# A change to a kernel

A Trainium2 kernel in raw Bass. Each change is traced through the code before it is run; then its result is given, and at the end why.

## The inputs

From the reference program:

~~~python
D_MODEL = 1024
BATCH = 1
SEQ = 512
DEPTH = 2
N_MIXERS = 4
EXPAND = 2
D_INNER = EXPAND * D_MODEL
NORM_EPS = 1e-6
ROPE_THETA = 10000.0
Q_BLOCK = 128
A_HEADS = 16
A_HEAD_DIM = D_INNER // A_HEADS
A_IDX_HEADS = 16
A_IDX_DIM = 64
A_TOPK_MAX = 256
A_SPLITS = (A_HEADS * A_HEAD_DIM, A_HEAD_DIM, A_HEAD_DIM, A_IDX_HEADS * A_IDX_DIM, A_IDX_DIM, A_IDX_HEADS, D_INNER)
B_HEADS = 16
B_HEAD_DIM = D_INNER // B_HEADS
B_CONFIGS = ((128, 1), (512, 4), (2048, 16))
C_HEADS = 8
C_QK_DIM = D_MODEL // C_HEADS
C_V_DIM = D_INNER // C_HEADS
C_CHUNK = 128
C_SPLITS = (C_HEADS * C_QK_DIM, C_HEADS * C_QK_DIM, D_INNER, D_INNER)
D_HEADS = 16
D_K_DIM = D_INNER // D_HEADS
D_V_DIM = D_INNER // D_HEADS
D_CHUNK = 64
kernel_name = "hybrid_dsa_dilated_retnet_hgrn2_trunk"
_drawn_inputs = setup_inputs
def setup_inputs(seed: int = 0) -> dict:
    key = jax.random.key(seed)
    ks = jax.random.split(key, 13)
    a_cols = sum(A_SPLITS)
    c_cols = sum(C_SPLITS)
    na, nb_, nc, nd = (_n_layers_of(m) for m in range(N_MIXERS))
    def w(k, shape, fan_in):
        return jax.random.normal(k, shape, jnp.float32) * (fan_in ** -0.5)
    return {
        "x": jax.random.normal(ks[0], (BATCH, SEQ, D_MODEL), jnp.float32),
        "norm_g": 1.0 + 0.02 * jax.random.normal(ks[1], (DEPTH, D_MODEL), jnp.float32),
        "final_g": 1.0 + 0.02 * jax.random.normal(ks[2], (D_MODEL,), jnp.float32),
        "a_w_in": w(ks[3], (na, D_MODEL, a_cols), D_MODEL),
        "a_w_out": w(ks[4], (na, D_INNER, D_MODEL), D_INNER),
        "b_w_in": w(ks[5], (nb_, D_MODEL, 4 * D_INNER), D_MODEL),
        "b_w_out": w(ks[6], (nb_, D_INNER, D_MODEL), D_INNER),
        "c_w_in": w(ks[7], (nc, D_MODEL, c_cols), D_MODEL),
        "c_w_out": w(ks[8], (nc, D_INNER, D_MODEL), D_INNER),
        "d_w_in": w(ks[9], (nd, D_MODEL, 4 * D_INNER), D_MODEL),
        "d_w_out": w(ks[10], (nd, D_INNER, D_MODEL), D_INNER),
        "hgrn_lb_logits": 0.5 * jax.random.normal(ks[11], (DEPTH, D_INNER), jnp.float32),
    }
def setup_inputs(seed=0):
    import zlib
    import numpy as np
    out = dict(_drawn_inputs(seed))
    spreads = {}
    factors = {'norm_g': 4.63, 'final_g': 2.786}
    for name, (base, spread) in spreads.items():
        noise = np.random.default_rng([zlib.crc32(name.encode()), seed]).standard_normal(out[name].shape)
        drawn = base * np.exp(spread * noise) if base else spread * noise
        out[name] = __import__('jax').numpy.asarray(drawn.astype(out[name].dtype))
    for name, factor in factors.items():
        out[name] = (out[name] * factor).astype(out[name].dtype)
    return out
~~~

## The kernel

This version passes the check below. Parts that the changes do not touch are left out, as marked.

~~~python
from contextlib import ExitStack
import numpy as np
import concourse.bass as bass
from concourse import mybir
F32 = mybir.dt.float32
F32R = mybir.dt.float32r
ALU = mybir.AluOpType
ACT = mybir.ActivationFunctionType
P = 128
D_MODEL, SEQ, D_INNER = 1024, 512, 2048
KT = D_MODEL // P
QB = SEQ // P
HEADS, HEAD_DIM = 16, 128
IDX_HEADS, IDX_DIM = 16, 64
IDX_TILES = IDX_HEADS * IDX_DIM // P
TOP_K = min(256, SEQ // 4)
NORM_EPS = 1e-6
SCALE = HEAD_DIM ** -0.5
IDX_SCALE = IDX_HEADS ** -0.5 * IDX_DIM ** -0.5
NEG = -3e38
CAUSAL, CHOSEN = -1e38, -2e38
CONFIGS = ((128, 1), (512, 4), (2048, 16))
OFF = [P * i * (i + 1) // 2 for i in range(QB)]
COLS = P * QB * (QB + 1) // 2
T_OFF = [0, SEQ, SEQ + 3 * P, SEQ + 5 * P]
LATE_GATES = 2
EARLY_GATES = HEADS - LATE_GATES
VALUES_BEHIND = 3
G_IK = 0
G_AT = IDX_DIM + IDX_HEADS
G_IQ = [1, 2, 3, 6, 7, 8, 9, 10]
G_V, G_K = 5, 11
G_Z = [4] + list(range(12, 12 + EARLY_GATES - 2))
G_Q = [G_Z[-1] + 1] + list(range(G_Z[-1] + 3, G_Z[-1] + 2 + HEADS + LATE_GATES))
G_Z += [G_Q[0] + 1] + G_Q[HEADS:]
G_OUT = [G_Q[-1] + 1, 0]
G_B = G_OUT[0] + HEADS
G_OUT[1] = G_B + 4 * HEADS
TILES = G_OUT[1] + HEADS
SLOTS = 4
AHEAD = 3
N_B = G_OUT[0]
PROJECTIONS = N_B + 4 * HEADS
BANK = [n % 2 for n in range(PROJECTIONS)]
BANK[2:6] = [3, 0, 4, 1]
BANK[N_B:] = [(0, 1, 6, 7)[i % 4] for i in range(4 * HEADS)]
TURN = [BANK[:n].count(BANK[n]) for n in range(PROJECTIONS)]
GROUP = 4
GROUPS_OF_HEADS = HEADS // GROUP
QUARTERS = 4
HALF = D_MODEL // 2
def second_tiles():
    order = [("q", 0), ("k", 0), ("v", 0, 0), ("v", 0, 1)]
    for p in range(GROUPS_OF_HEADS):
        h = GROUP * p
        order += [("v", p, 2), ("v", p, 3), ("q", h + 1), ("k", h + 1), ("q", h + 2), ("k", h + 2), ("z", h), ("z", h + 1),
                  ("z", h + 2), ("z", h + 3), ("q", h + 3), ("k", h + 3)]
        if p < GROUPS_OF_HEADS - 1:
            order += [("v", p + 1, 0), ("v", p + 1, 1), ("q", h + GROUP), ("k", h + GROUP)]
    return {name: G_B + i for i, name in enumerate(order)}
def second_ends():
    ends = []
    for p in range(GROUPS_OF_HEADS):
        h = GROUP * p
        ends += [("q", h), ("k", h), ("q", h + 1), ("k", h + 1)] + [("v", p, i) for i in range(QUARTERS)]
        ends += [("q", h + 2), ("k", h + 2), ("z", h), ("z", h + 1), ("q", h + 3), ("k", h + 3), ("z", h + 2), ("z", h + 3)]
    return {name: G_B + 1 + i for i, name in enumerate(ends)}
def second_uses():
    uses = []
    for p in range(GROUPS_OF_HEADS):
        h = GROUP * p
        uses += [("q", h), ("k", h), ("block", p, 0), ("block", p, 1), ("q", h + 1), ("k", h + 1), ("block", p, 2),
                 ("block", p, 3), ("q", h + 2), ("k", h + 2), ("z", h), ("z", h + 1), ("q", h + 3), ("k", h + 3),
                 ("z", h + 2), ("z", h + 3)]
    return {name: N_B + i for i, name in enumerate(uses)}
G_OF, ENDS, USES = second_tiles(), second_ends(), second_uses()
NAME_OF = {g: name for name, g in G_OF.items()}
OUT_SLOT, SPARE_SLOT, TABLE_SLOT = SLOTS, SLOTS + 1, SLOTS + 2
def second_slots():
    slots, before = {}, {}
# ... lines 81 to 93 left out
SLOT_OF, HELD_BY = second_slots()
def done_at(g):
    return ENDS[NAME_OF[g]] if g in NAME_OF else g + 1
H_GAP = {2: 2, 3: 3, 4: 4, 6: 7, 7: 8, 8: 9, 10: 12, 11: 13, 12: 14}
H_END = {0: (0, 1), 4: (5, 6), 8: (10, 11), 12: (15,)}
R_IQ, R_K = 1, 1 + IDX_TILES
R_Q = R_K + 1
R_B = R_Q + HEADS
assert TOP_K == P == 8 * HEADS and T_OFF[-1] + P == COLS
ALL = slice(0, SEQ)
CHOOSING = slice(TOP_K, SEQ)
M_ORDER = (0, 1, 2, 3, 4, 6, 7, 5)
ENDING = 3
FEATURES = D_MODEL // 2
S_BANK, T_BANK = 2, 5
SPREAD_BANK = 3
SCORE_BLOCKS, FREE_BLOCKS = (2, 3, 4), (1, 0)
BEGUN = 3
LEAD = 3
FILL, FILL_BEHIND = ((0, 2), (0, 3), (0, 4)), ((1, 2), (1, 3))
WARM, WARM_BANK = 10, 7
IQ_STEPS = range(3, IDX_TILES)
VECTOR_HEADS = range(HEADS, 2 * HEADS - 1)
CUT = T_OFF[2]
GROUPS = (((0, 1, 0, 1),), ((0, 2, 1, 3),), ((0, 2, 2, 3), (2, 1, 7, 1)), ((0, 2, 3, 3), (2, 2, 8, 1)))
def turned_before(n):
    by_vector = sum(x in VECTOR_HEADS for x in range(n))
    return n - by_vector, by_vector
def last_bank(n):
    return T_BANK + 2 if n < HEADS else BANK[USES[("k", 0)]]
def n_of(g):
    return g if g < G_OUT[0] else USES[NAME_OF[g]]
def build(nc, xT, x_rows, last_gains, weights, rope_tables, dilated_bias, causal_bias, ident_in, out):
    with ExitStack() as ctx:
        def sb(name, shape, dt=F32):
            return ctx.enter_context(nc.sbuf_tensor(name, shape, dt))
        def sem(name):
            return ctx.enter_context(nc.semaphore(name))
        ps = ctx.enter_context(nc.psum_tensor("ps", [P, 8, SEQ], F32))
# ... lines 133 to 174 left out
        o_los = [o_lo[:, 0, :], o_lo[:, 1, :], k_lo, v_lo[:, :]]
        ik = sb("ik", [P, 2, SEQ], F32R)
        score = sb("score", [P, COLS - P])
        def over(name, at, size):
            return nc.alloc_sbuf_tensor_at(name, [P, size], F32R, offset=at)
        row = 4 * SEQ
        fourth_hi, fourth_lo = over("fourth_hi", square_at, SEQ), over("fourth_lo", cos_at, SEQ)
        value_hi = [q_hi[:, 0, :], q_hi[:, 1, :], ik[:, 0, :], fourth_hi[:, :]]
        value_lo = [q_lo[:, 0, :], q_lo[:, 1, :], ik[:, 1, :], fourth_lo[:, :]]
        spare_hi, spare_lo = over("spare_hi", gated_at + 12 * row, D_MODEL), over("spare_lo", gated_at + 14 * row, D_MODEL)
        late_hi, late_lo = over("late_hi", table_at, D_MODEL), over("late_lo", table_at + 2 * row, D_MODEL)
# ... lines 186 to 226 left out
        u_hi_ready, u_lo_ready = sem("u_hi_ready"), sem("u_lo_ready")
        ik_lo_ready = sem("ik_lo_ready")
        first_ready = sem("first_ready")
        inv_turned_ready, diagonal_ready, spread_done = (
# ... lines 231 to 236 left out
        rotated_ready, sin_ready, cos_ready = sem("rotated_ready"), sem("sin_ready"), sem("cos_ready")
        rope_hi_ready, rope_lo_ready = sem("rope_hi_ready"), sem("rope_lo_ready")
        iwT_ready, iw_turned, iw_ready = sem("iwT_ready"), sem("iw_turned"), sem("iw_ready")
        idx_done, rel_ready, score_ready = sem("idx_done"), sem("rel_ready"), sem("score_ready")
# ... lines 241 to 258 left out
        def rotated_at(r):
            if r <= R_IQ or r in (R_K, R_B):
                return rotated_ready, {R_K: R_IQ + 2, R_B: R_IQ + 3}.get(r, r + 1)
            head, part = divmod(r - R_B, 2)
            n = n_of(G_IQ[r - R_IQ] if r < R_K else G_Q[r - R_Q] if r < R_B else G_OF[("qk"[part], head)])
            return bank_read[BANK[n]], TURN[n] + 1
        first, rest = slice(0, P), slice(P, D_MODEL // 2)
        def landed(g):
            return 16 * (g // 2 + (g % 2 or g < 2))
        def hi_count(g):
            return g + 4
        def lo_count(g):
            return g - 2
        def slot_of(g):
            return SLOT_OF[g] if g >= G_B else g % SLOTS
        def wait_for_tile(eng, g):
            if g < 3:
                eng.wait_ge(early_lo_ready, 4 + g)
            else:
                eng.wait_ge(w_lo_ready, lo_count(g))
# ... lines 279 to 281 left out
            def load_tile(g):
                if g >= 2:
                    wait_for_tile(sp, 0 if g == 4 else g - 2)
                sp.dma_start(w_raw[:, g % 2, :], weights[g]).then_inc(w_landed[g % 2], 16)
            def load_rows(i):
                sp.dma_start(rows[:, 2 * i:2 * i + 2, :], x_rows[i]).then_inc(rows_landed[i], 16)
            def load_half(g, part, landed):
                sp.dma_start(w_raw[:, g, part], weights[g][:, part]).then_inc(landed, 16)
            def load_x(m):
                sp.dma_start(h[:, m, :], xT[m * P:(m + 1) * P, :]).then_inc(x_landed[m], 16)
# ... lines 292 to 323 left out
        def _(pe):
            def sum_squares():
                pe.wait_ge(squares_added, KT - 1)
                for i in range(QB):
                    last = pe.matmul(ps[:, S_BANK, i:i + 1], square_sum[:, i * P:(i + 1) * P], ones[:, 0:1],
                                     start=(i == 0), stop=(i == QB - 1))
                last.then_inc(sum_done, 1)
            def spread(bank, diagonals):
                pe.wait_ge(diagonal_ready, diagonals)
                pe.wait_ge(ones_r_ready, 1)
                pe.matmul(ps[:, bank, :], ones_r[:, :], diag_hi, start=True, stop=False)
                pe.matmul(ps[:, bank, :], ones_r[:, :], diag_lo, start=False, stop=True).then_inc(spread_done, 1)
            def step(g, at, tokens=ALL):
                k = M_ORDER[at]
                blk = slice(k * P, (k + 1) * P)
                out, high, low = ps[:, BANK[n_of(g)], tokens], his[slot_of(g)][:, blk], los[slot_of(g)][:, blk]
                pe.matmul(out, high, u_hi[:, k, tokens], start=(at == 0), stop=False)
                pe.matmul(out, high, u_lo[:, k, tokens], start=False, stop=False)
                last = pe.matmul(out, low, u_hi[:, k, tokens], start=False, stop=(at == KT - 1))
                if at == KT - 1:
                    last.then_inc(tile_done, 1)
            def project(g, part=range(KT), tokens=ALL, u_after=None):
                n = n_of(g)
                if 0 in part:
                    if TURN[n]:
                        pe.wait_ge(bank_read[BANK[n]], TURN[n])
                    wait_for_tile(pe, g)
                for at in part:
                    if u_after is not None:
                        pe.wait_ge(u_lo_ready, u_after + at + 1)
                    step(g, at, tokens)
            def values(p, quarter, blocks, halves=range(2)):
                g = G_OF[("v", p, quarter)]
                if 0 in halves:
                    wait_for_tile(pe, g)
                for j in blocks:
                    n, tokens = USES[("block", p, j)], slice(j * P, (j + 1) * P)
                    out = ps[:, BANK[n], :]
                    if quarter == 0 and 0 in halves:
                        pe.wait_ge(bank_read[BANK[n]], TURN[n])
                    for half in halves:
                        at, cols = 2 * quarter + half, slice(half * HALF, (half + 1) * HALF)
                        k, high, low = M_ORDER[at], his[slot_of(g)][:, cols], los[slot_of(g)][:, cols]
                        pe.matmul(out, u_hi[:, k, tokens], high, start=(at == 0), stop=False)
                        pe.matmul(out, u_hi[:, k, tokens], low, start=False, stop=False)
                        last = pe.matmul(out, u_lo[:, k, tokens], high, start=False, stop=(at == KT - 1))
                return last
            def first_values(p):
                for quarter in range(QUARTERS):
                    last = values(p, quarter, (0, 1))
                last.then_inc(values_done, 1)
            def last_values(p):
                values(p, 0, (2, 3)).then_inc(tile_done, 1)
                values(p, 1, (2, 3)).then_inc(tile_done, 1)
                values(p, 2, (2,))
                values(p, 3, (2,)).then_inc(values_done, 1)
                values(p, 2, (3,)).then_inc(tile_done, 1)
                values(p, 3, (3,)).then_inc(tile_done, 1)
            def turn_iw():
                pe.wait_ge(iwT_ready, 1)
                pe.wait_ge(ident_landed, 16)
                for i in range(1, QB):
                    last = pe.transpose(ps[:, T_BANK, (i - 1) * IDX_HEADS:i * IDX_HEADS],
                                        iwT[:, i * P:(i + 1) * P], ident[0:IDX_HEADS, 0:IDX_HEADS])
                last.then_inc(iw_turned, 1)
            def index_scores(t):
                pe.wait_ge(rope_lo_ready, t + R_IQ + 1)
                if t == 0:
                    pe.wait_ge(rstd_ready, 1)
                    pe.wait_ge(iw_ready, 1)
                    pe.wait_ge(bank_read[3], 1)
                    pe.wait_ge(bank_read[4], 1)
                for s, head in enumerate((first_head, second_head)):
                    for kk, i in enumerate((3, 2, 1)):
                        if t:
                            pe.wait_ge(score_ready, 6 * (t - 1) + 3 * s + kk + 1)
                        out = ps[:, (S_BANK, T_BANK)[s] + i - 1, 0:(i + 1) * P]
                        qs, ks = slice(i * P, (i + 1) * P), slice(0, (i + 1) * P)
                        pe.matmul(out, head[:, t % 2, qs], ik[:, 0, ks], start=True, stop=False)
                        pe.matmul(out, head[:, t % 2, qs], ik[:, 1, ks], start=False, stop=True).then_inc(idx_done, 1)
            def turn_v(g):
                n = n_of(g)
                pe.wait_ge(bank_read[BANK[n]], TURN[n] + 1)
                for j in range(QB):
                    last = pe.transpose(ps[:, T_BANK + 1, j * P:(j + 1) * P], v_f[:, j * P:(j + 1) * P], ident[:, :])
                last.then_inc(v_turned, 1)
            def scores(n, hi, lo, r):
                pe.wait_ge(rope_lo_ready, r + 1)
                if n:
                    pe.wait_ge(scores_read, n * QB - QB + 2)
                pe.matmul(ps[:, S_BANK, 2 * P:4 * P], hi[:, 0:P], k_both[:, :, 0:P], start=True, stop=False)
                pe.matmul(ps[:, S_BANK, 2 * P:3 * P], lo[:, 0:P], k_hi[:, 0:P], start=False, stop=True)
                for i in range(1, QB):
                    if n:
                        pe.wait_ge(scores_read, n * QB - QB + i + 1)
                    out = ps[:, S_BANK + i - 1, 0:(i + 1) * P]
                    qs, ks = slice(i * P, (i + 1) * P), slice(0, (i + 1) * P)
                    pe.matmul(out, hi[:, qs], k_hi[:, ks], start=True, stop=False)
                    pe.matmul(out, hi[:, qs], k_lo[:, ks], start=False, stop=False)
                    pe.matmul(out, lo[:, qs], k_hi[:, ks], start=False, stop=True).then_inc(scores_done, 1)
            def turn_probs(n):
                pe.wait_ge(probs_ready, n * QB + QB)
                if n:
                    pe.wait_ge(gated_ready, n)
                for b, js in enumerate(((0,), (1,), (2, 3))):
                    for j in js:
                        for i in range(j, QB):
                            at = T_OFF[j] - T_OFF[js[0]] + (i - j) * P
                            src = OFF[i] + j * P
                            last = pe.transpose(ps[:, T_BANK + b, at:at + P], probs[:, src:src + P], ident[:, :])
                    last.then_inc(probs_turned, 1)
            def last_key_block(n, high, low):
                cols = slice(T_OFF[QB - 1], COLS)
                out = ps[:, last_bank(n), 0:2 * P]
                pe.matmul(out, high, pT_both[:, :, cols], start=True, stop=False)
                return pe.matmul(out[:, 0:P], low, pT_hi[:, cols], start=False, stop=True)
            def output_of_group(n):
                pe.wait_ge(gated_ready, n)
                p, head = divmod(n - HEADS, GROUP)
                cols_of = slice(head * P, (head + 1) * P)
                number = turned_before(n)[1]
                for j in range(QB - 1):
                    if head == 0:
                        x = USES[("block", p, j)]
                        pe.wait_ge(bank_read[BANK[x]], TURN[x] + 1)
                    pe.wait_ge(turned_lo_ready, 2 * number + (1 if T_OFF[j] < CUT else 2))
                    out = ps[:, T_BANK, j * P:SEQ]
                    cols = slice(T_OFF[j], T_OFF[j] + SEQ - j * P)
# ... lines 452 to 480 left out
            def out_block(t, m, first, final):
                g = G_OUT[0] + t
                blk = slice(m * P, (m + 1) * P)
                out, hi, lo = ps[:, m, :], o_his[t % 4], o_los[t % 4]
                pe.matmul(out, w_hi[:, g % SLOTS, blk], hi, start=first, stop=False)
                pe.matmul(out, w_hi[:, g % SLOTS, blk], lo, start=False, stop=False)
                return pe.matmul(out, w_lo[:, g % SLOTS, blk], hi, start=False, stop=final)
            def rows_block(t, bank, first, final):
                g = G_OUT[1] + t
                i, f = divmod(M_ORDER.index(bank), 2)
                tokens, features = slice(i * P, (i + 1) * P), slice(f * FEATURES, (f + 1) * FEATURES)
                out, hi, lo = ps[:, bank, :], o_his[t % 4], o_los[t % 4]
                pe.matmul(out, hi[:, tokens], w_hi[:, g % SLOTS, features], start=first, stop=False)
                pe.matmul(out, lo[:, tokens], w_hi[:, g % SLOTS, features], start=False, stop=False)
                return pe.matmul(out, hi[:, tokens], w_lo[:, g % SLOTS, features], start=False, stop=final)
            def wait_for_head(layer, t):
                wait_for_tile(pe, G_OUT[layer] + t)
                pe.wait_ge(o_lo_ready, layer * HEADS + t + 1)
# ... lines 499 to 521 left out
            def begin_first(blocks):
                for t, m in blocks:
                    wait_for_head(0, t)
                    if t == 0:
                        pe.wait_ge(scores_read, HEADS * QB)
                        if m in bank_read:
                            pe.wait_ge(bank_read[m], BANK[0:N_B].count(m))
                    out_block(t, m, t == 0, False)
# ... lines 530 to 579 left out
            def begin_blocks(t, blocks):
                wait_for_head(1, t)
                for m in blocks:
                    rows_block(t, m, t == 0, False)
# ... lines 584 to 608 left out
            def high_step(g, at, tokens, hi, lo):
                k = M_ORDER[at]
                blk = slice(k * P, (k + 1) * P)
                out = ps[:, BANK[n_of(g)], tokens]
                pe.wait_ge(w_hi_ready, hi)
                pe.matmul(out, w_hi[:, g % SLOTS, blk], u_hi[:, k, tokens], start=(at == 0), stop=False)
                pe.wait_ge(early_lo_ready, lo)
                pe.matmul(out, w_lo[:, g % SLOTS, blk], u_hi[:, k, tokens], start=False, stop=False)
            def low_step(g, at, tokens):
                k = M_ORDER[at]
                blk = slice(k * P, (k + 1) * P)
                last = pe.matmul(ps[:, BANK[n_of(g)], tokens], w_hi[:, g % SLOTS, blk], u_lo[:, k, tokens],
                                 start=False, stop=(at == KT - 1))
                if at == KT - 1:
                    last.then_inc(tile_done, 1)
# ... lines 624 to 680 left out
        def _(act):
            def split_w(g):
                act.wait_ge(w_landed[g % 2], landed(g))
                if g >= G_B:
                    act.wait_ge(tile_done, done_at(HELD_BY[g]))
                elif g >= SLOTS:
                    act.wait_ge(tile_done, g - SLOTS + 1)
                act.activation(his[slot_of(g)], w_raw[:, g % 2, :], ACT.Copy).then_inc(w_hi_ready, 1)
            def split_u(layer, m):
                act.activation(u_hi[:, m, :], h[:, m, :], ACT.Copy,
                               scale=gain[:, layer * KT + m:layer * KT + m + 1]).then_inc(u_hi_ready, 1)
            def norm():
                for at, m in enumerate(M_ORDER):
                    act.wait_ge(residual_ready, at + 1)
                    split_u(1, m)
                    act.activation(square[:, at, :], h[:, m, :], ACT.Square).then_inc(squares_ready, 1)
            def square_part(at):
                act.wait_ge(residual_ready, KT + at + 1)
                act.activation(out_squares[:, at, :], out_parts[:, at, :], ACT.Square,
                               accum_out=last_sums[:, at:at + 1]).then_inc(squares_ready, 1)
            def last_root(i):
                act.wait_ge(squares_ready, KT + 2 * i + 2)
                act.wait_ge(root_bias_ready, i + 1)
                act.activation(root_turned[:, i:i + 1], last_sums[:, 2 * i + 1:2 * i + 2], ACT.Sqrt, scale=1.0 / D_MODEL,
                               bias=root_bias[:, i:i + 1]).then_inc(root_ready, 1)
            def scale_part(at):
                act.wait_ge(rows_gained, at + 1)
                act.wait_ge(inv_turned_ready, 2 + at // 2 + 1)
                act.activation(out_parts[:, at, :], out_parts[:, at, :], ACT.Copy,
                               scale=inv_turned[:, at // 2:at // 2 + 1]).then_inc(rows_scaled, 1)
            def last_norm():
# ... lines 712 to 724 left out
            def square_rows(i):
                act.wait_ge(rows_landed[i], 16)
                act.activation(rows[:, 2 * i:2 * i + 2, :], rows[:, 2 * i:2 * i + 2, :], ACT.Square,
                               accum_out=row_sums[:, i:i + 1]).then_inc(rows_summed, 1)
            def root(out, sums):
                act.activation(out, sums, ACT.Sqrt, scale=1.0 / D_MODEL, bias=eps[:, 0:1]).then_inc(root_ready, 1)
            def rope_hi(r, out):
                act.wait_ge(*rotated_at(r))
                act.activation(out, rotated[:, r % 2, :], ACT.Copy).then_inc(rope_hi_ready, 1)
            def index_hi(t):
                r, half = R_IQ + t, P // 2
                act.wait_ge(*rotated_at(r))
                if t >= 2:
                    act.wait_ge(idx_done, 6 * (t - 1))
                act.activation(first_head[0:half, t % 2, CHOOSING], rotated[0:half, r % 2, CHOOSING], ACT.Copy)
                act.activation(second_head[half:P, t % 2, CHOOSING], rotated[half:P, r % 2, CHOOSING],
                               ACT.Copy).then_inc(rope_hi_ready, 1)
            def relu(t):
                for s in range(2):
                    for kk, i in enumerate((3, 2, 1)):
                        act.wait_ge(idx_done, 6 * t + 3 * s + kk + 1)
                        bank = ps[:, (S_BANK, T_BANK)[s] + i - 1, 0:(i + 1) * P]
                        act.activation(bank, bank, ACT.Relu).then_inc(rel_ready, 1)
            def v_part():
                act.wait_ge(v_turned, 1)
                act.activation(v_hi[:, :], ps[:, T_BANK + 1, :], ACT.Copy).then_inc(v_hi_ready, 1)
            def high_values(p, j):
                act.activation(value_hi[j], ps[:, BANK[USES[("block", p, j)]], :], ACT.Copy,
                               scale=inv_turned[:, j:j + 1]).then_inc(v_hi_ready, 1)
            def first_high_values(p):
                act.wait_ge(values_done, 2 * p + 1)
                act.wait_ge(o_done, HEADS + GROUP * p)
                act.wait_ge(inv_turned_ready, 2)
                high_values(p, 0)
                high_values(p, 1)
            def silu(z, row, g):
                n = n_of(g)
                act.wait_ge(bank_read[BANK[n]], TURN[n] + 1)
                if row % GROUP == GROUP - 1 and g >= G_B:
                    act.wait_ge(row_multiplied, row // GROUP + 1)
                act.activation(gated[:, row, :], z_f[:, :], ACT.Silu).then_inc(silu_ready, 1)
# ... lines 766 to 776 left out
            def probs_hi(n):
                for b, (at, end) in enumerate(((0, T_OFF[1]), (T_OFF[1], T_OFF[2]), (T_OFF[2], COLS))):
                    act.wait_ge(probs_turned, turned_before(n)[0] * 3 + b + 1)
                    act.activation(pT_hi[:, at:end], ps[:, T_BANK + b, 0:end - at],
                                   ACT.Copy).then_inc(pT_hi_ready, 1)
            def read_last(n):
                act.wait_ge(o_done, n + 1)
                if n:
                    act.wait_ge(low_parts_added, n)
                act.activation(last_both, ps[:, last_bank(n), 0:2 * P], ACT.Copy).then_inc(last_read, 1)
            def turned_hi(n):
                act.wait_ge(blocks_turned, turned_before(n)[1] + 1)
                act.wait_ge(o_done, n)
                for part in (slice(0, CUT), slice(CUT, COLS)):
                    act.activation(pT_hi[:, part], turned[:, part], ACT.Copy).then_inc(turned_hi_ready, 1)
            def split_o(layer, t):
                act.wait_ge(gated_ready, layer * HEADS + t + 1)
# ... lines 794 to 799 left out
                elif t >= 2:
                    act.wait_ge(tile_done, G_OUT[layer] + (t - 2 if t < 4 else t - 3))
                act.activation(o_his[t % 4], gated[:, t, :], ACT.Copy).then_inc(o_hi_ready, 1)
            def head_a(hd):
                attend, rope = 2 <= hd < HEADS + 2, 1 <= hd < HEADS + 1
# ... lines 805 to 850 left out
                    silu(HEADS + z, z, G_OF[("z", z)])
                if hd:
                    read_last(n)
                if gating and not ending:
                    silu(HEADS + z + 1, z + 1, G_OF[("z", z + 1)])
                    act.preload_act_table(ACT.Exp)
                if ending:
                    act.preload_act_table(ACT.Exp)
                    exps(n + 1)
                    split_o(1, 2)
                    silu(n + 1, hd, G_OF[("z", hd)])
                    probs_hi(n + 1)
            def out_projections(layer):
                for t in range(layer, HEADS):
                    if t < HEADS - 2:
                        split_o(layer, t + 2)
                    if t == HEADS - 3:
                        act.preload_act_table(ACT.Sqrt)
                    if G_OUT[layer] + t + 2 < TILES:
                        split_w(G_OUT[layer] + t + 2)
            def split_half(g, part, landed):
                act.wait_ge(landed, 16)
                act.activation(w_hi[:, g, part], w_raw[:, g, part], ACT.Copy).then_inc(w_hi_ready, 1)
            def first_u(m):
                act.wait_ge(x_landed[m], 16)
                split_u(0, m)
            one, other = slice(0, D_MODEL // 2), slice(D_MODEL // 2, D_MODEL)
            for m in range(2):
                act.dma_start(h[:, m, :], xT[m * P:(m + 1) * P, :]).then_inc(x_landed[m], 16)
            act.dma_start(w_raw[:, 1, one], weights[1][:, one]).then_inc(halves_landed[1], 16)
            act.preload_act_table(ACT.Sqrt)
            split_half(0, first, first_block_landed)
            split_half(0, rest, halves_landed[0])
            act.wait_ge(gain_ready, 1)
            act.wait_ge(first_hi_ready, 1)
            act.wait_ge(x_landed[1], 16)
            act.activation(u_hi[:, 1, :], h[:, 1, :], ACT.Copy, scale=gain[:, 1:2]).then_inc(u_hi_ready, 2)
            split_half(1, one, halves_landed[1])
            first_u(2)
            first_u(3)
            split_half(0, other, w_landed[0])
            split_half(1, other, w_landed[1])
            for m in (4, 6, 7, 5):
                first_u(m)
            act.wait_ge(third_landed, 16)
            act.activation(w_hi[:, 2, :], third_raw, ACT.Copy).then_inc(w_hi_ready, 1)
            split_w(3)
            split_w(4)
            for i in range(QB):
                square_rows(i)
            act.wait_ge(eps_ready, 1)
            act.wait_ge(rows_summed, QB)
            root(root_turned[:, :], row_sums[:, :])
            act.preload_act_table(ACT.Silu)
            split_w(5)
            act.wait_ge(rotated_ready, 1)
            act.activation(ik[0:P // 2, 0, :], rotated[0:P // 2, 0, :], ACT.Copy)
            act.activation(ik[P // 2:P, 0, :], rotated[0:P // 2, 0, :], ACT.Copy).then_inc(rope_hi_ready, 1)
            index_hi(0)
            act.wait_ge(ik_lo_ready, 1)
            act.activation(ik[P // 2:P, 1, :], ik[0:P // 2, 1, :].bitcast(F32), ACT.Copy).then_inc(rope_lo_ready, 1)
            split_w(6)
            split_w(G_Z[0] + AHEAD)
            index_hi(1)
            silu(0, 0, G_Z[0])
            relu(0)
            index_hi(2)
            split_w(G_V + AHEAD)
            for t in IQ_STEPS:
                relu(t - 2)
                index_hi(t)
                split_w(G_IQ[t] + AHEAD)
            split_w(G_K + AHEAD)
            relu(IDX_TILES - 2)
            rope_hi(R_K, k_hi)
            split_w(G_Z[1] + AHEAD)
            silu(1, 1, G_Z[1])
            relu(IDX_TILES - 1)
            act.wait_ge(score_ready, 6 * IDX_TILES)
            act.activation(left, score[:, :], ACT.Copy).then_inc(left_ready, 1)
            for z in range(2, EARLY_GATES - 1):
                split_w(G_Z[z] + AHEAD)
                silu(z, z, G_Z[z])
                if z == VALUES_BEHIND:
                    v_part()
            split_w(G_Q[1] + 1)
            z = EARLY_GATES - 1
            head_a(0)
            head_a(1)
            silu(z, z, G_Z[z])
            act.preload_act_table(ACT.Exp)
            for hd in range(2, HEADS + 3):
                head_a(hd)
            out_projections(0)
            norm()
            split_w(G_OF[("v", 0, 0)])
            split_w(G_OF[("v", 0, 1)])
            act.wait_ge(sum_done, 1)
            root(root_turned[:, :], ps[:, S_BANK, 0:QB])
            act.preload_act_table(ACT.Exp)
            for hd in range(HEADS):
                head_b(hd)
            out_projections(1)
            last_norm()
        @block.vector
        def _(dve):
            def norm():
                for at, m in enumerate(M_ORDER):
                    if at < KT - 1:
                        dve.wait_ge(y_done, at + 1)
                    else:
                        dve.wait_ge(tile_done, G_OUT[0] + HEADS)
                    dve.tensor_tensor(h[:, m, :], ps[:, m, :], h[:, m, :], ALU.add).then_inc(residual_ready, 1)
                    if at:
                        dve.wait_ge(u_hi_ready, KT + at)
                        u_part(1, at - 1)
                dve.wait_ge(u_hi_ready, 2 * KT)
                u_part(1, KT - 1)
            def turn_h(part):
                m, second = divmod(part, 2)
# ... lines 971 to 994 left out
            def last_inverse(i):
                dve.wait_ge(root_ready, 2 + i + 1)
                dve.reciprocal(inv_turned[:, i:i + 1], root_turned[:, i:i + 1]).then_inc(inv_turned_ready, 1)
# ... lines 998 to 1016 left out
            def u_part(layer, at):
                m = M_ORDER[at]
                dve.scalar_tensor_tensor(out=u_lo[:, m, :], in0=h[:, m, :],
                                         scalar=gain[:, layer * KT + m:layer * KT + m + 1],
                                         in1=u_hi[:, m, :].bitcast(F32), op0=ALU.mult,
                                         op1=ALU.subtract).then_inc(u_lo_ready, 1)
            def split_early(g, part, count, raw=None):
                dve.wait_ge(w_hi_ready, count)
                dve.tensor_tensor(w_lo[:, g, part], w_raw[:, g, part] if raw is None else raw,
                                  w_hi[:, g, part].bitcast(F32), ALU.subtract).then_inc(early_lo_ready, 1)
            def inverse_of_rows(done):
                dve.wait_ge(root_ready, done)
                dve.reciprocal(inv_turned[:, :], root_turned[:, :]).then_inc(inv_turned_ready, 1)
            def halved_diagonal(done):
# ... lines 1031 to 1034 left out
                for i in range(QB):
                    cols = slice(i * P, (i + 1) * P)
                    dve.wait_ge(diag_hi_ready, done + i + 1)
                    dve.scalar_tensor_tensor(out=diag_lo[:, cols], in0=ident[:, :], scalar=inv_turned[:, i:i + 1],
                                             in1=diag_hi[:, cols].bitcast(F32), op0=ALU.mult,
                                             op1=ALU.subtract).then_inc(diagonal_ready, 1)
            def scale_tables(roots):
                for s in range(2):
                    dve.tensor_tensor(scaled[:, s, :], table[:, s, :], roots, ALU.mult).then_inc(tables_scaled, 1)
            def scale_values(g):
                n = n_of(g)
                dve.wait_ge(tile_done, g + 1)
                dve.tensor_tensor(v_f[:, :], ps[:, BANK[n], :], rstd[:, :], ALU.mult).then_inc(bank_read[BANK[n]], 1)
            def scale_gate(z, g):
                n = n_of(g)
                dve.wait_ge(tile_done, done_at(g))
                if z:
                    dve.wait_ge(silu_ready, z)
                dve.tensor_tensor(z_f[:, :], ps[:, BANK[n], :], rstd[:, :], ALU.mult).then_inc(bank_read[BANK[n]], 1)
# ... lines 1054 to 1062 left out
            def scale_first(rows_of, done, ready, roots):
                dve.wait_ge(first_ready, done)
                dve.tensor_tensor(rotated[rows_of, 0, :], rotated[rows_of, 0, :], roots[rows_of, :],
                                  ALU.mult).then_inc(rotated_ready, ready)
            def key_rope():
# ... lines 1068 to 1074 left out
                dve.wait_ge(bank_read[BANK[n]], TURN[n] + 1)
                dve.wait_ge(rope_lo_ready, R_K - 1)
                dve.tensor_tensor(rotated[:, R_K % 2, :], by_cos[:, :], by_sin[:, :],
                                  ALU.add).then_inc(rotated_ready, 1)
            def rope(r, g):
                n, half = n_of(g), P // 2
                past = r - R_IQ - 1 - (r > R_K) - (r > R_B)
                dve.wait_ge(tile_done, done_at(g))
                dve.wait_ge(*rotated_at(r - 1))
# ... lines 1084 to 1088 left out
                dve.wait_ge(cos_ready, past + 1)
                dve.wait_ge(rope_lo_ready, r - 1)
                dve.tensor_tensor(rotated[:, r % 2, :], ps[:, BANK[n], :], by_sin[:, :],
                                  ALU.add).then_inc(bank_read[BANK[n]], 1)
# ... lines 1093 to 1102 left out
            def index_rope(t):
                r, n = R_IQ + t, n_of(G_IQ[t])
                dve.wait_ge(tile_done, G_IQ[t] + 1)
                dve.wait_ge(*rotated_at(r - 1))
# ... lines 1107 to 1116 left out
                if r >= 2:
                    dve.wait_ge(rope_lo_ready, r - 1)
                dve.tensor_tensor(rotated[:, r % 2, CHOOSING], ps[:, BANK[n], CHOOSING], by_sin[:, CHOOSING],
                                  ALU.add).then_inc(bank_read[BANK[n]], 1)
# ... lines 1121 to 1131 left out
            def take_eight(r):
                for i in range(1, QB):
                    if r:
                        dve.wait_ge(top8_taken, r * 3 + i - 3)
                    dve.max(top8[:, i - 1, :], left[:, OFF[i] - P:OFF[i] + i * P]).then_inc(top8_ready, 1)
                for i in range(1, QB):
                    dve.wait_ge(top8_ready, r * 3 + i)
                    part = left[:, OFF[i] - P:OFF[i] + i * P]
                    dve.match_replace(part, top8[:, i - 1, :], part, CHOSEN).then_inc(top8_taken, 1)
# ... lines 1141 to 1159 left out
            def invert(n):
                dve.wait_ge(exp_done, n * QB + QB)
                dve.reciprocal(inv_den[:, :], den[:, :]).then_inc(inv_ready, 1)
# ... lines 1163 to 1174 left out
            def probs_lo(n):
                for b, (at, end) in enumerate(((0, T_OFF[1]), (T_OFF[1], T_OFF[2]), (T_OFF[2], COLS))):
                    dve.wait_ge(pT_hi_ready, turned_before(n)[0] * 3 + b + 1)
                    dve.tensor_tensor(pT_lo[:, at:end], ps[:, T_BANK + b, 0:end - at],
                                      pT_hi[:, at:end].bitcast(F32), ALU.subtract).then_inc(pT_lo_ready, 1)
            def v_part():
                dve.wait_ge(v_hi_ready, 1)
                dve.tensor_tensor(v_lo[:, :], ps[:, T_BANK + 1, :], v_hi[:, :].bitcast(F32),
                                  ALU.subtract).then_inc(v_lo_ready, 1)
            def low_values(p, j, ready, cols=ALL):
                n = USES[("block", p, j)]
                dve.wait_ge(v_hi_ready, 1 + QB * p + j + 1)
                return dve.scalar_tensor_tensor(out=value_lo[j][:, cols], in0=ps[:, BANK[n], cols],
                                                scalar=inv_turned[:, j:j + 1], in1=value_hi[j][:, cols].bitcast(F32),
                                                op0=ALU.mult, op1=ALU.subtract).then_inc(ready or bank_read[BANK[n]], 1)
            def add_last(n):
                dve.wait_ge(last_read, n + 1)
                end = ps[:, T_BANK, (QB - 1) * P:SEQ]
                dve.tensor_tensor(end, end, last_high, ALU.add).then_inc(high_added, 1)
                dve.wait_ge(high_added, n + 1)
                dve.tensor_tensor(end, end, last_low, ALU.add).then_inc(low_parts_added, 1)
                dve.wait_ge(low_parts_added, n + 1)
            def gate(n, row):
                dve.wait_ge(o_done, n + 1)
                if n < 2 * HEADS - 1:
                    add_last(n)
                dve.wait_ge(silu_ready, n + 1)
                dve.tensor_tensor(gated[:, row, :], ps[:, T_BANK, :], gated[:, row, :],
                                  ALU.mult).then_inc(gated_ready, 1)
            def keep_output(n, row):
                dve.wait_ge(o_done, n + 1)
                add_last(n)
                dve.tensor_copy(gated[:, row, :], ps[:, T_BANK, :]).then_inc(gated_ready, 1)
            def split_o(layer, t):
                dve.wait_ge(o_hi_ready, layer * HEADS + t + 1)
                dve.tensor_tensor(o_los[t % 4], gated[:, t, :], o_his[t % 4].bitcast(F32),
                                  ALU.subtract).then_inc(o_lo_ready, 1)
            def head_a(hd):
                attend, roped, finish = 2 <= hd < HEADS + 2, 1 <= hd < HEADS + 1, 3 <= hd < HEADS + 3
# ... lines 1214 to 1271 left out
            def first_u(at):
                dve.wait_ge(u_hi_ready, at + 1)
                u_part(0, at)
# ... lines 1275 to 1348 left out
            head_a(1)
            scale_gate(EARLY_GATES - 1, G_Z[EARLY_GATES - 1])
            take_eight(taken + 1)
            assert taken + 2 == TOP_K // 8
            dve.wait_ge(top8_taken, 3 * TOP_K // 8)
            dve.scalar_tensor_tensor(out=bias_a[:, P:COLS], in0=score[:, :], scalar=CHOSEN, in1=left, op0=ALU.add,
                                     op1=ALU.subtract).then_inc(bias_ready, 1)
            dve.wait_ge(bias_ready, 1)
            dve.wait_ge(causal_landed, 16)
            dve.wait_ge(bias_landed, 16)
            for hd in range(2, HEADS + 3):
                head_a(hd)
            for t in range(2, HEADS):
                split_o(0, t)
            norm()
            first_rope()
            inverse_of_rows(2)
            dve.wait_ge(inv_turned_ready, 2)
            halved_diagonal(QB)
            dve.wait_ge(spread_done, 2)
            roots = ps[:, SPREAD_BANK, :]
            scale_first(ALL_ROWS, 3, 1, roots)
            scale_tables(roots)
            dve.wait_ge(tables_scaled, 4)
            for hd in range(HEADS):
                head_b(hd)
            for t in range(BEGUN, HEADS):
                split_o(1, t)
            last_rows()
        @block.gpsimd
        def _(pool):
            def split_w(g, moved=0):
                if moved:
                    pool.wait_ge(rope_lo_ready, moved)
                pool.wait_ge(w_hi_ready, hi_count(g))
                pool.tensor_tensor(los[slot_of(g)], w_raw[:, g % 2, :], his[slot_of(g)].bitcast(F32),
                                   ALU.subtract).then_inc(w_lo_ready, 1)
            def add_all_squares():
                for at in range(1, KT):
                    pool.wait_ge(squares_ready, at + 1)
                    if at == KT - 2:
                        pool.wait_ge(u_lo_ready, 2 * KT)
                    if at > 1:
                        pool.wait_ge(squares_added, at - 1)
                    pool.tensor_tensor(square_sum[:, :], square[:, 0, :] if at == 1 else square_sum[:, :],
                                       square[:, at, :], ALU.add).then_inc(squares_added, 1)
            def gain_parts():
                pool.wait_ge(gain_rows_landed, 16)
                for at in range(KT - 1):
                    pool.wait_ge(squares_ready, KT + at + 1)
                    pool.tensor_tensor(out_parts[:, at, :], out_parts[:, at, :], gain_rows[:, at % 2, :],
                                       ALU.mult).then_inc(rows_gained, 1)
            def rope_lo(r, hi, lo):
                pool.wait_ge(rope_hi_ready, r + 1)
                pool.tensor_tensor(lo, rotated[:, r % 2, :], hi.bitcast(F32), ALU.subtract).then_inc(rope_lo_ready, 1)
            def index_lo(t, split):
                pool.wait_ge(w_lo_ready, lo_count(split))
                r, low, high = R_IQ + t, slice(0, P // 2), slice(P // 2, P)
                pool.wait_ge(rope_hi_ready, r + 1)
                if t == 0:
                    pool.wait_ge(rope_lo_ready, R_IQ)
                pool.tensor_tensor(first_head[high, t % 2, CHOOSING], rotated[low, r % 2, CHOOSING],
                                   first_head[low, t % 2, CHOOSING].bitcast(F32), ALU.subtract)
                pool.tensor_tensor(second_head[low, t % 2, CHOOSING], rotated[high, r % 2, CHOOSING],
                                   second_head[high, t % 2, CHOOSING].bitcast(F32),
                                   ALU.subtract).then_inc(rope_lo_ready, 1)
            def normalise(n):
                pool.wait_ge(inv_ready, n + 1)
                for i in (3, 2, 1, 0):
                    cols = slice(OFF[i], OFF[i] + (i + 1) * P)
                    pool.tensor_scalar(probs[:, cols], probs[:, cols], inv_den[:, i:i + 1], 1.0, ALU.mult,
                                       ALU.mult).then_inc(probs_ready, 1)
            def order(n):
                pool.wait_ge(inv_ready, n + 1)
                blocks = ordered[:, :].rearrange("p (b c) -> p b c", c=P)
                for i in (3, 2, 1, 0):
                    for first, count, place, step in GROUPS[i]:
                        cols = slice(OFF[i] + first * P, OFF[i] + (first + count) * P)
                        last = pool.tensor_scalar(blocks[:, place:place + (count - 1) * step + 1:step, :],
                                                  probs[:, cols].rearrange("p (b c) -> p b c", c=P),
                                                  inv_den[:, i:i + 1], 1.0, ALU.mult, ALU.mult)
                    last.then_inc(probs_ready, 1)
            def turned_lo(n):
                number = turned_before(n)[1]
                pool.wait_ge(o_done, n)
                for k, part in enumerate((slice(0, CUT), slice(CUT, COLS))):
                    pool.wait_ge(turned_hi_ready, 2 * number + k + 1)
                    pool.tensor_tensor(pT_lo[:, part], turned[:, part], pT_hi[:, part].bitcast(F32),
                                       ALU.subtract).then_inc(turned_lo_ready, 1)
            def head_a(hd):
                attend, rope = 2 <= hd < HEADS + 2, 1 <= hd < HEADS + 1
                if 0 < hd < HEADS + LATE_GATES:
                    split_w(G_Q[hd] + 2)
                if attend:
                    normalise(hd - 2)
                if rope:
                    slot = (hd - 1) % 2
                    rope_lo(R_Q + hd - 1, q_hi[:, slot, :], q_lo[:, slot, :])
            def multiply_row(p):
                row, kept = GROUP * p, GROUP * p + GROUP - 1
                pool.wait_ge(silu_ready, HEADS + row + 1)
                pool.wait_ge(gated_ready, HEADS + row + 1)
                pool.tensor_tensor(gated[:, row, :], gated[:, row, :], gated[:, kept, :],
                                   ALU.mult).then_inc(row_multiplied, 1)
            def head_b(hd):
                n, r, (p, place) = HEADS + hd - 1, R_B + 2 * hd, divmod(hd, GROUP)
                first, ending = G_B + 4 + 4 * hd, hd == HEADS - 1
                if hd:
                    order(n)
                if place == GROUP - 1:
                    multiply_row(p)
                split_w(first)
                split_w(first + 1)
                if hd:
                    turned_lo(n)
                rope_lo(r, v_hi[:, :], v_lo[:, :])
                early = place != 1 and not ending
                if early:
                    split_w(first + 2)
                rope_lo(r + 1, k_hi, k_lo)
                if not early:
                    split_w(first + 2)
                if not ending:
                    split_w(first + 3)
                if ending:
                    normalise(n + 1)
            def out_projections(layer):
                for t in range(layer, HEADS):
                    if G_OUT[layer] + t + 2 < TILES:
                        split_w(G_OUT[layer] + t + 2)
            pool.memset(score[:, :], 0.0).then_inc(score_zeroed, 1)
            pool.wait_ge(score_zeroed, 1)
            split_w(3)
            split_w(4)
            pool.wait_ge(causal_landed, 16)
            for i in range(1, QB):
                last = pool.tensor_copy(score[:, OFF[i] - P + i * P:OFF[i] + i * P], bias_a[:, 0:P])
            last.then_inc(score_zeroed, 1)
            split_w(5)
            low = slice(0, P // 2)
            pool.wait_ge(rope_hi_ready, 1)
            pool.wait_ge(score_zeroed, 2)
            pool.tensor_tensor(ik[low, 1, :], rotated[low, 0, :], ik[low, 0, :].bitcast(F32),
                               ALU.subtract).then_inc(ik_lo_ready, 1)
            index_lo(0, 5)
            split_w(6, moved=R_IQ + 1)
            index_lo(1, 6)
            split_w(G_Z[0] + AHEAD, moved=R_IQ + 2)
            index_lo(2, G_Z[0] + AHEAD)
            split_w(G_V + AHEAD, moved=R_IQ + 3)
            for t in IQ_STEPS:
                tile = G_IQ[t] + AHEAD
                index_lo(t, tile - 1)
                split_w(tile, moved=R_IQ + t + 1)
            split_w(G_K + AHEAD, moved=R_IQ + IDX_TILES)
            rope_lo(R_K, k_hi, k_lo)
            for z in range(1, EARLY_GATES - 1):
                split_w(G_Z[z] + AHEAD)
            split_w(G_Q[1] + 1)
            for hd in range(HEADS + 3):
                head_a(hd)
            out_projections(0)
            add_all_squares()
            split_w(G_OF[("v", 0, 0)])
            split_w(G_OF[("v", 0, 1)])
            for hd in range(HEADS):
                head_b(hd)
            out_projections(1)
            gain_parts()
ALL_ROWS = slice(0, P)
def rotary_table(rows_per_head, sin):
    dim = 2 * rows_per_head
    freqs = np.float32(10000.0) ** (-np.arange(0, dim, 2, dtype=np.float32) / np.float32(dim))
    angle = np.arange(SEQ, dtype=np.float32)[None, :] * freqs[np.arange(P) % rows_per_head][:, None]
    if not sin:
        return np.cos(angle)
    return np.sin(angle) * np.where(np.arange(P) // rows_per_head % 2 == 0, 1, -1).astype(np.float32)[:, None]
def constants():
    dist = np.arange(P)[:, None] - (np.arange(SEQ)[None, :] - (SEQ - P))
    times = sum(((dist >= 0) & (dist <= window) & (dist % dilation == 0)).astype(np.float64)
                for window, dilation in CONFIGS)
    dilated = np.where(times > 0, np.log(np.maximum(times, 1)) / SCALE, NEG).astype(np.float32)
    causal = np.where(np.arange(P)[:, None] >= np.arange(P)[None, :], 0, CAUSAL).astype(np.float32)
    tables = np.stack([rotary_table(64, False), rotary_table(64, True), rotary_table(32, False),
                       rotary_table(32, True)], 1)
    return tables.astype(np.float32), dilated, causal, np.eye(P, dtype=np.float32)
def tiles_of(w):
    n = w.shape[1] // P
    return w.reshape(KT, P, n, P).transpose(2, 1, 0, 3).reshape(n, P, D_MODEL)
def kernel(**inputs):
    from concourse import bacc
    from concourse.bass_utils import run_bass_kernel_spmd
    a_in, b_in = np.asarray(inputs["a_w_in"])[0], np.asarray(inputs["b_w_in"])[0]
    ends = np.cumsum([D_INNER, HEAD_DIM, HEAD_DIM, IDX_HEADS * IDX_DIM, IDX_DIM, IDX_HEADS])
    aq, ak, av, aiq, aik, aiw, az = np.split(a_in, ends, axis=1)
    first = np.zeros((D_MODEL, P), a_in.dtype)
    first[:, 0:IDX_DIM], first[:, IDX_DIM:IDX_DIM + IDX_HEADS] = aik, aiw
    weights = np.empty((TILES, P, D_MODEL), a_in.dtype)
    weights[G_IK], weights[G_V], weights[G_K] = tiles_of(first)[0], tiles_of(av)[0], tiles_of(ak)[0]
    weights[G_IQ], weights[G_Z] = tiles_of(aiq), tiles_of(az)
    weights[G_Q[:HEADS]] = tiles_of(aq)
    weights[G_OUT[0]:G_OUT[0] + HEADS] = np.asarray(inputs["a_w_out"])[0].reshape(HEADS, P, D_MODEL)
    bq, bk, _, bz = tiles_of(b_in).reshape(4, HEADS, P, D_MODEL)
# ... lines 1552 to 1572 left out
    args = [nc.dram_tensor(name, a.shape, mybir.dt.from_np(a.dtype), kind="ExternalInput").ap()
            for name, a in arrays.items()]
    args.append(nc.dram_tensor("out", (QB, 2, P, SEQ), F32, kind="ExternalOutput").ap())
# ... lines 1576 to 1579 left out
~~~

## The check

Each version is built for the chip and then run in the instruction-level simulator with its race detector on. The run must end, and the outputs must be finite and agree with the reference within bounds. A version can fail by a data race, a semaphore race, a deadlock, NaN or inf, wrong values, a read of memory that it has not written, or a refusal by the build. The simulator fills memory that was never written with NaN and refuses most reads of bytes that still belong to an earlier tile.

## Change 1, to the kernel above

~~~diff
--- before.py
+++ after.py
@@ -1405,8 +1405,6 @@
                 pool.wait_ge(w_lo_ready, lo_count(split))
                 r, low, high = R_IQ + t, slice(0, P // 2), slice(P // 2, P)
                 pool.wait_ge(rope_hi_ready, r + 1)
-                if t == 0:
-                    pool.wait_ge(rope_lo_ready, R_IQ)
                 pool.tensor_tensor(first_head[high, t % 2, CHOOSING], rotated[low, r % 2, CHOOSING],
                                    first_head[low, t % 2, CHOOSING].bitcast(F32), ALU.subtract)
                 pool.tensor_tensor(second_head[low, t % 2, CHOOSING], rotated[high, r % 2, CHOOSING],
~~~

### Trace

1. The diff has one hunk, in GpSimd's `index_lo(t, split)`. It removes `if t == 0: pool.wait_ge(rope_lo_ready, R_IQ)`, with R_IQ = 1. Touched: semaphore `rope_lo_ready`, and the order between GpSimd's `index_lo(0, 5)` and whoever makes the first increment of `rope_lo_ready`. No buffer, shape or index changes.

2. Who makes the first increment? ScalarE: `act.wait_ge(ik_lo_ready, 1)`, then `act.activation(ik[P // 2:P, 1, :], ik[0:P // 2, 1, :].bitcast(F32), ACT.Copy).then_inc(rope_lo_ready, 1)`. That takes the value 0 to 1. Every later increment printed is on GpSimd: `rope_lo` and `index_lo`, each `.then_inc(rope_lo_ready, 1)`. So the semaphore has two incrementing engines, and the removed wait stood between the first ScalarE increment and the first GpSimd one.

3. GpSimd's order near the start: `split_w(5)`; wait `rope_hi_ready` 1 and `score_zeroed` 2; the tensor_tensor into `ik[low, 1, :]` with `.then_inc(ik_lo_ready, 1)`; then `index_lo(0, 5)`. In it: `pool.wait_ge(w_lo_ready, lo_count(5))`, that is 3; `pool.wait_ge(rope_hi_ready, 2)`; then two tensor_tensor instructions, the second incrementing `rope_lo_ready`.

4. ScalarE's order: the ik high copies with `rope_hi_ready` to 1; `index_hi(0)`, whose second activation raises `rope_hi_ready` to 2; then the wait on `ik_lo_ready` 1; then the duplicate copy of ik low with `rope_lo_ready` +1; then `split_w(6)`.
Does `rope_hi_ready` >= 2 imply the duplicate copy is done? No: `index_hi(0)` stands before that copy in ScalarE's queue. After the change, GpSimd's increment and ScalarE's increment may come in either order.

5. Which waits can meet the mixed increments? At value 1: `split_w(6, moved=R_IQ + 1)` waits for 2, so both are needed. On TensorE, `index_scores(0)` runs `pe.wait_ge(rope_lo_ready, t + R_IQ + 1)` = 2, again both. On VectorE, `if r >= 2: dve.wait_ge(rope_lo_ready, r - 1)`: for `index_rope(1)`, r = 2, the wait is for 1. That guards writing `rotated[:, 0, CHOOSING]`, slot r % 2 = 0, which GpSimd's ik low tensor_tensor reads as `rotated[low, 0, :]`, and ScalarE's ik copies read.

6. With the wait present, value 1 means only that the ScalarE duplicate is done, which follows `ik_lo_ready` 1 and thus the GpSimd read of slot 0. Now value 1 can also come from `index_lo(0)` on GpSimd. Is slot 0 still safe then in data? GpSimd's ik low subtract precedes `index_lo(0)` on the same queue, but the Trainium skill's page on GPSIMD states that the eight cores are not held together by consecutive Pool instructions; completion gates only what waits on the instruction's own semaphore. So data ordering through the other instruction's increment is weaker too. ScalarE's reads of slot 0 for ik hi end by `rope_hi_ready` 1, which GpSimd waited on.

7. Whatever the data, the wait for 1 by VectorE can be met by either of two increments from two engines that nothing orders. This is the definition of a semaphore race. Does some other line order them? ScalarE's duplicate waits on `ik_lo_ready`, the GpSimd instruction before `index_lo(0)`; nothing makes ScalarE wait for `index_lo(0)` nor GpSimd for the duplicate. `w_lo_ready` >= 3 comes from GpSimd's own `split_w`, whose `w_hi_ready` need is `hi_count(5)` = 9, issued by ScalarE before the duplicate. None closes it.

8. Could the wait for 1 already be past in every schedule? VectorE's `index_rope(1)` middle lines are left out, but the printed line waits for r - 1 = 1 when r = 2. Later waits for 2, such as r = 3, need both in either order, so they stay met by the full set.

9. Deadlock: removing a wait adds none. Overwriting `first_head`: t = 0 is the first use; the halves written by `index_lo(0)` are disjoint from those of `index_hi(0)`. `ik` is not read by `index_lo`, so those data stay ordered by the wait for 2 in `index_scores(0)`.

10. Weighing: values would very likely remain right, since all sums of two still need both increments. The fault met first is the unordered pair of increments on `rope_lo_ready` with VectorE's wait for 1 between them. It stands on every schedule as a missing order, and a race detector is expected to report it. The data risk on `rotated` slot 0 comes second. Forecast: a semaphore race.

Verdict before the run: it fails with a semaphore race (chance of passing: 6 in 100).

### Result

The version failed with a semaphore race.

~~~text
SemaphoreRace: DVE (I-7142) waits for semaphore $165 rope_lo_ready >= 1, which can be met by Pool (I-9637) (incremented it to 1) and also by Activation (I-5583) (incremented it to 2): on hardware the wait may pass after either.
~~~

## Trying a fix

Steps 5 and 7 found it: DVE (I-7142) is `index_rope(1)` waiting for 1, Pool (I-9637) is `index_lo(0)`, and Activation (I-5583) is the duplicate. Asking for 2 there counts both; the other printed waits already need 2 or more.

~~~diff
--- before.py
+++ after.py
@@ -1116,5 +1116,5 @@
                 dve.wait_ge(cos_ready, t)
                 if r >= 2:
-                    dve.wait_ge(rope_lo_ready, r - 1)
+                    dve.wait_ge(rope_lo_ready, max(r - 1, R_IQ + 1))
                 dve.tensor_tensor(rotated[:, r % 2, CHOOSING], ps[:, BANK[n], CHOOSING], by_sin[:, CHOOSING],
                                   ALU.add).then_inc(bank_read[BANK[n]], 1)
~~~

A count of 2 needs both unordered increments, and the third comes from `index_lo(1)`, behind GpSimd's own wait for 2. The stricter wait also needs `index_hi(0)`, whose `rotated_ready` count of 2 `index_rope(1)` already waits for, so no cycle is seen. Slot 0 stays guarded through the duplicate. The remaining risk is a wait for 1 in a left-out line, which seems unlikely. Chance of passing: 91 in 100.

The patched version passed the check.

The run confirms that asking for 2 in `index_rope(1)` closes the race without a new fault or a deadlock; it was not run on a chip. The patch removes the reported race and keeps the deleted wait out. It gives up one overlap: the write of `rotated` slot 0 now also waits for GpSimd's `index_lo(0, 5)`, which does not read that slot. No other printed wait needs mending.

## Why change 1 failed

The rule is that of a wait for at least a count: an increment it did not count is safe when ordered after the wait, or after the increments that it counted, and races when it is ordered after neither and the wait can be met by it in place of one that was counted. Before the change, `pool.wait_ge(rope_lo_ready, R_IQ)` put GpSimd's first increment after ScalarE's, so a count of 1 had one meaning.

For a chip the printed lines show no harm to `rotated` slot 0 at this wait in the failing version. If ScalarE's increment comes first, its `ik_lo_ready` wait covers the subtract's read of slot 0. If `index_lo(0)`'s comes first, the Trainium skill's page on GPSIMD says that a core starts the next instruction only when it has finished its share of the one before, and that an instruction completes only when all eight cores are done; completion of `index_lo(0)` therefore implies that the subtract has read slot 0. So the patch gives the count one meaning again; the printed lines show no wrong data at this wait that it mends. This was not run on a chip.

The trace in hindsight. The forecast was right. Steps 4 and 7 decided it: `index_hi(0)` supplies `rope_hi_ready` 2 before ScalarE's copy, and no other printed wait orders the two increments. Step 5 picked out the wait for 1, and raising that wait to 2 was enough for the patched version to pass.

Step 8 rested partly on left-out `index_rope` lines, yet the message confirms a VectorE wait for 1.

Step 6 goes too far where it calls the data ordering through the other instruction's increment weaker, and step 10 repeats it as a data risk: the lack of a barrier matters to a following Pool instruction, while a wait on the completion of `index_lo(0)` also covers the earlier subtract. The results do not test this, and the forecast did not rest on it.

To carry over. When removing a wait placed before an increment, list every increment of the same semaphore. For each wait on it, check that every increment which the wait does not count is still ordered after the wait, or after the increments that it counts.
